# A change to a kernel

A Trainium2 kernel in raw Bass. Each change is traced through the code before it is run; then its result is given, and at the end why.

## The inputs

From the reference program:

~~~python
D_MODEL = 1024
BATCH = 1
SEQ = 256
DEPTH = 1
CHUNK = 64
HEAD_DIM = 64
N_HEADS_SB = 4
N_HEADS_CH = 8
CONV_CH = 256
CONV_WIDTH = 3
N_PREV_CHUNKS = 8
BAND = (N_PREV_CHUNKS + 1) * CHUNK
REL_CLIP = 128
Q_BLOCK = 128
D_SB = N_HEADS_SB * HEAD_DIM
D_CH = N_HEADS_CH * HEAD_DIM
D_MIX = D_SB + D_CH + CONV_CH
D_IN = 3 * D_SB + 3 * D_CH + 3 * CONV_CH
N_OUT_GROUPS = D_MIX // HEAD_DIM
D_FF = ((8 * D_MODEL // 3 + 255) // 256) * 256
EPS = 1e-6
GMLP_WIDTH = 768
GMLP_GROUPS = 4
GMLP_GROUP_DIM = GMLP_WIDTH // GMLP_GROUPS
GMLP_CHUNK = 128
HEADS_PER_GROUP = 4
DILATED_GROUPS = ((128, 1), (512, 4), (2048, 16))
N_ATTN_GROUPS = 3
N_ATTN_HEADS = N_ATTN_GROUPS * HEADS_PER_GROUP
ATTN_WIDTH = N_ATTN_HEADS * HEAD_DIM
ATTN_OUT_WIDTH = HEADS_PER_GROUP * HEAD_DIM
ATTN_BLOCK = 128
ROPE_THETA = 500000.0
ROT_DIM = HEAD_DIM // 4
N_BRANCHES = 2
IN_WIDTH = 2 * GMLP_WIDTH + 3 * ATTN_WIDTH + N_BRANCHES * D_MODEL
D_FF_2 = 2816
_drawn_inputs = setup_inputs
def setup_inputs(seed=0):
    out = dict(first_inputs(seed))
    for name, value in second_inputs(seed + 1).items():
        if name != "x":
            out[name + "_2"] = value
    return out
def setup_inputs(seed=0):
    import zlib
    import numpy as np
    out = dict(_drawn_inputs(seed))
    spreads = {}
    factors = {'q_norm_w': 4.219,
     'k_norm_w': 5.337,
     'out_norm_w': 3.388,
     'ffn_norm_w': 4.665,
     'mix_norm_g_2': 7.198,
     'gmlp_norm_g_2': 27.676,
     'ffn_norm_g_2': 16.537,
     'conv_b_2': 47.222,
     'final_norm_g_2': 8.111,
     'b_spatial_2': 3.419}
    for name, (base, spread) in spreads.items():
        noise = np.random.default_rng([zlib.crc32(name.encode()), seed]).standard_normal(out[name].shape)
        drawn = base * np.exp(spread * noise) if base else spread * noise
        out[name] = __import__('jax').numpy.asarray(drawn.astype(out[name].dtype))
    for name, factor in factors.items():
        out[name] = (out[name] * factor).astype(out[name].dtype)
    return out
~~~

## The kernel

This version passes the check below. Parts that the changes do not touch are left out, as marked.

~~~python
from contextlib import ExitStack
import numpy as np
import concourse.bass as bass
from concourse import mybir
F32 = mybir.dt.float32
F32R = mybir.dt.float32r
I32 = mybir.dt.int32
ALU = mybir.AluOpType
ACT = mybir.ActivationFunctionType
AX = mybir.AxisListType
P = 128
T = 256
TT = T // P
# ... lines 14 to 28 left out
FF_STEPS = D_FF // UF
GMLP = 768
# ... lines 31 to 44 left out
JOBS2 += [("v01", "p", (12, 13)), ("vg", "p", (14, 3)), ("gv", "p", (4, 5))]
# ... lines 46 to 58 left out
U_IN2 = U_DOWN1 + FF_STEPS
U_WB = U_IN2 + len(IN2)
# ... lines 61 to 137 left out
for _name, _, _ in JOBS2:
    END_UNIT[BANKS2[_name][-1], ("in2", _name)] = U_IN2 + end2(_name)
END_UNIT.update({(3, ("out1", 3)): U_FF1 - 1, (WB_BANKS[3], ("wb", 3)): U_WB, (7, ("wa", 3)): U_OUT2 - 1,
                 (7, ("down1", 7)): U_IN2 - 1, (7, ("down2", 3)): N_UNITS - 2, (0, ("rest2", 0)): N_UNITS - 1})
# ... lines 142 to 163 left out
def build(nc, A, out):
    with ExitStack() as ctx:
        def sb(name, shape, dt=F32, scope=ctx):
            return scope.enter_context(nc.sbuf_tensor(name, shape, dt))
# ... lines 168 to 186 left out
        after = sb("after", [P, P], F32R)
# ... lines 188 to 230 left out
        vg = sb("vg", [P, TT, GMLP], scope=s2)
# ... lines 232 to 263 left out
        unit_hi, unit_lo, unit_used = sem("unit_hi"), sem("unit_lo"), sem("unit_used")
# ... lines 265 to 288 left out
        rope_in, rope_ready, q2_ready = sem("rope_in"), sem("rope_ready"), sem("q2_ready")
        s2_max, s2_exp, p2_normed = sem("s2_max"), sem("s2_exp"), sem("p2_normed")
        gates_done = sem("gates_done")
        gv_sq, gv_root, gv_normed, gv_act = sem("gv_sq"), sem("gv_root"), sem("gv_normed"), sem("gv_act")
# ... lines 293 to 314 left out
        def freed(eng, b, what):
            eng.wait_ge(psum_free[b], use(b, what) + 1)
# ... lines 317 to 410 left out
        def _(act):
# ... lines 412 to 416 left out
            def split(u):
                if u >= N_UNITS:
                    return
                s = u % RING
                act.wait_ge(unit_loaded[s], 16 * (u // RING) + 16)
                if u >= RING:
                    act.wait_ge(unit_used, u - RING + 1)
                act.copy(whi[s][:], raw[s][:]).then_inc(unit_hi, 1)
# ... lines 425 to 668 left out
            def gate_act_of(blk, i):
                act.wait_ge(gate_in, 1 + FF_STEPS * blk + i)
                act.activation(ga[:], ga[:], (ACT.Silu, ACT.Gelu)[blk]).then_inc(gate_act, 1)
# ... lines 672 to 674 left out
            def ff(blk, U, n):
# ... lines 676 to 682 left out
                                             scale=col("conv2", c + 2))
                    ins.then_inc(gate_tap, 1)
                for i in range(FF_STEPS):
                    split(U + 2 * i + 2)
                    if i == 0:
                        squares_high(n)
                    if i > 0:
                        gate_act_of(blk, i - 1)
                    full(act, 0, (gate, i))
                    act.copy(side[:], psum[:, 0:2, T:2 * T]).then_inc(gate_side, 1)
                    if i > 0:
                        ff_high(blk, i - 1)
                    split(U + 2 * i + 3)
                    if blk == 1 and i > 0:
                        newest_tap(i)
                    full(act, 2, (up, i))
                    act.copy(us[:], psum[:, 2:4, T:2 * T]).then_inc(up_side, 1)
                    if i == 0:
                        root(n)
                        if blk == 1:
                            newest_tap(0)
                    if (blk, i) == (0, 7):
                        act.wait_ge(rope_in, 2)
                        act.activation(rope[:, 4:6, :], rope[:, 2:4, :], ACT.Sin).then_inc(rope_ready, 1)
                    if blk == 1 and i == 0:
                        act.dma_start(final_gain[:], A["final_gain"]).then_inc(gain_loaded, 16)
                    if blk == 1 and 2 <= i < 6:
                        j = i - 2
                        full(act, 4 + j, ("xt", j))
                        act.copy(xt[:, j % 2, j // 2 * WIDE:(j // 2 + 1) * WIDE], bank[4 + j][:]).then_inc(psum_free[4 + j], 1)
                gate_act_of(blk, FF_STEPS - 1)
                ff_high(blk, FF_STEPS - 1)
            act.dma_start(wsp[:], A["wsp"]).then_inc(wsp_loaded, 16)
            act.dma_start(bsp[:], A["bsp"]).then_inc(bsp_loaded, 16)
            ff(0, U_FF1, 1)
            for u in range(U_DOWN1, U_IN2):
                split(u + 2)
                if u == U_IN2 - 1:
                    root_table()
                tiles_of(u, U_DOWN1, FF_K, "down1", 0, "mix_norm", hh)
            def u_gelu(j):
                act.wait_ge(gu_in, 3 + j)
                act.activation(uT[:, 2 * j:2 * j + 2, :], uT[:, 2 * j:2 * j + 2, :], ACT.Gelu).then_inc(u_done, 1)
            def exp2(h):
                if h == 0:
                    act.wait_ge(s2_max, 1)
                for t in range(TT):
                    c = slice(0, P) if t == 0 else slice(P, 3 * P)
                    ins = act.activation(S2[:, h, :, c], S2[:, h, :, c], ACT.Exp, bias=small[:, 64 + 2 * h + t:65 + 2 * h + t],
                                         accum_out=small[:, 80 + 2 * h + t:81 + 2 * h + t])
                ins.then_inc(s2_exp, 1)
            def evac_pt2(r):
                if r:
                    full(act, 7, ("o2", 0))
                for i in range(PT_BANKS):
                    w = min(4 * P, (PT_BLOCKS - 4 * i) * P)
                    full(act, 2 + i, ("pt2", r, i))
                    act.copy(PT2[:, 4 * P * i:4 * P * i + w], bank[2 + i][:, 0:w]).then_inc(psum_free[2 + i], 1)
            def yb_high(r):
                full(act, 7, ("o2", r))
                act.copy(yh[:, 6 + r, :], bank[7][:, r * T:(r + 1) * T]).then_inc(yb_hi, 1)
            for n, (name, kind, part) in enumerate(IN2):
                u = U_IN2 + n
                if n in (11, 12):
                    yb_high(n - 11)
                if n == 0:
                    squares_high(2)
                if n == 1:
                    root(2)
                split(u + 2)
                if n == 1:
                    act.wait_ge(r_ready, 2)
                if n in (3, 5, 7):
                    g = (n - 3) // 2
                    full(act, 2, ("tq", g))
                    act.activation(qT2[:, g, :, :], bank[2][:], ACT.Copy, scale=HD ** -0.5).then_inc(psum_free[2], 1)
                    full(act, 3, ("tk", g))
                    act.copy(kT2[:, g, :, :], bank[3][:]).then_inc(psum_free[3], 1)
                if n in (8, 9):
                    exp2(2 * n - 16)
# ... lines 763 to 769 stand in the diff
                    side_half(name, 0)
                    if n in (17, 21):
                        j = 1 if n == 17 else 0
                        act.wait_ge(gu_in, 1 if n == 17 else 2)
                        act.activation(gates[:, j, :, :], gates[:, j, :, :], ACT.Sigmoid).then_inc(gates_done, 1)
                    if n == 22:
                        u_gelu(0)
                        u_gelu(1)
                    side_half(name, 1)
                if part == 1:
                    if name.startswith("qk"):
                        evac_pair(2, name, lambda t: qk2[:, t, :])
                    elif name == "v01":
                        evac_pair(2, name, lambda t: v2[:, t, 0:WIDE])
                    elif name == "vg":
                        for t in range(TT):
                            full(act, t, ("in2", name))
                            act.activation(v2[:, t, WIDE:ATT], bank[t][:, 0:UF], ACT.Copy, scale=rcol[:, t:t + 1])
                            act.activation(vg[:, t, 0:UF], bank[t][:, UF:WIDE], ACT.Copy, scale=rcol[:, t:t + 1])\
# ... lines 789 to 796 stand in the diff
                act.copy(yh[:, 2 * j:2 * j + 2, :], uT[:, 2 * j:2 * j + 2, :]).then_inc(ya_hi, 1)
            split(U_WA + 1)
            split(U_WA + 2)
            split(U_OUT2)
            for b in range(4):
                if b == 2:
                    split(U_OUT2 + 1)
                act.wait_ge(merged, b + 1)
                for k in ((slice(2 * b, 2 * b + 2),) if b < 3 else (slice(6, 7), slice(7, 8))):
                    act.copy(mh[:, k, :], gates[:, 0, k, :]).then_inc(m_hi, 1)
            root_table()
            for u in range(U_OUT2, U_FF2 - 2):
                f = 2 * (u - U_OUT2)
                split(u + 2)
                for g in range(max(f - 1, 0), f + 1):
                    out2_tile(g)
                    out2_square(g)
            split(U_FF2)
            split(U_FF2 + 1)
            for g in range(3, 6):
                out2_tile(g)
            for g in range(3, 6):
                out2_square(g)
            for g in range(6, KT):
                out2_tile(g)
                out2_square(g)
            ff(1, U_FF2, 3)
            def final_square(j):
                t, c = j % 2, slice(j // 2 * WIDE, (j // 2 + 1) * WIDE)
                freed(act, 4 + j, ("down2", j))
                act.activation((ga, ua, us, side)[j][:].rearrange("p j t -> p (j t)"), xt[:, t, c], ACT.Square,
                               accum_out=ss[:, j:j + 1]).then_inc(final_sq, 1)
            for u in range(U_DOWN2, N_UNITS):
                split(u + 2)
                if u == U_DOWN2 + 6:
                    final_square(0)
                    final_square(1)
                    root_table()
            def final_out(t):
                act.wait_ge(final_part, t + 1)
                act.wait_ge(final_sq, 3 + 2 * t)
                act.activation(root_out[:, t:t + 1], ss[:, 2 + t:3 + t], ACT.Sqrt, bias=root_in[:, t:t + 1],
                               scale=1.0 / D).then_inc(final_root, 1)
                act.wait_ge(final_r, t + 1)
                for c in ACT_PIECES:
                    act.activation(xg[:, t, c], xg[:, t, c], ACT.Copy, scale=root_out[:, t:t + 1]).then_inc(rest_ready, 1)
                for i, c in enumerate(ACT_PIECES):
                    act.wait_ge(rest_ready, len(ACT_PIECES) * t + i + 1)
                    act.dma_start(out[:, t, c], xg[:, t, c]).then_inc(stored, 16)
            final_square(2)
            final_out(0)
            scr = side[:].rearrange("p j t -> p (j t)")
            freed(act, 1, ("rest2", 1))
            act.activation(scr[:, 0:CUT], xt[:, 1, WIDE:WIDE + CUT], ACT.Square, accum_out=ss_part).then_inc(final_sq, 1)
            freed(act, 0, ("rest2", 0))
            act.activation(scr[:, CUT:WIDE], xt[:, 1, WIDE + CUT:D], ACT.Square, accum_out=ss[:, 3:4]).then_inc(final_sq, 1)
            final_out(1)
        @block.vector
        def _(dve):
            n_order = [0]
            def done(ins):
                n_order[0] += 1
                ins.then_inc(dve_order, 1)
                dve.wait_ge(dve_order, n_order[0])
            def split(u):
                if u >= N_UNITS:
                    return
                s = u % RING
                dve.wait_ge(unit_hi, u + 1)
                dve.tensor_tensor(wlo[s][:], raw[s][:], whi[s][:], ALU.subtract).then_inc(unit_lo, 1)
            def split_piece(q):
                u, a, b = PIECES[q]
                s = u % RING
                if q == 0:
                    dve.wait_ge(first_hi, 1)
                elif b == UNIT:
                    dve.wait_ge(unit_hi, u + 1)
                else:
                    dve.wait_ge(piece_hi, pieces_before(u) + a // (b - a))
                dve.tensor_tensor(wlo[s][:, a:b], raw[s][:, a:b], whi[s][:, a:b], ALU.subtract)\
# ... lines 877 to 1240 left out
            for u in range(U_DOWN1, U_IN2):
                split(u + 2)
                tiles_of(u, U_DOWN1, FF_K, "down1", 8, "mix_norm", 2, hh, hl)
            def rope_heads(g):
                v = qk2[:].rearrange("p t (h d) -> p t h d", d=HD)
                lo_, up_ = v[:, :, :, 0:ROT // 2], v[:, :, :, ROT // 2:ROT]
                sin = bc(rope[:, 4, :].rearrange("p (t j) -> p t j", t=TT), 2, 2 * HG)
                cos = bc(rope[:, 5, :].rearrange("p (t j) -> p t j", t=TT), 2, 2 * HG)
                m = [rtmp[:, k, :].rearrange("p (t h j) -> p t h j", t=TT, h=2 * HG) for k in range(4)]
                dve.tensor_tensor(m[0], lo_, cos, ALU.mult)
                dve.tensor_tensor(m[1], up_, sin, ALU.mult)
                dve.tensor_tensor(m[2], lo_, sin, ALU.mult)
                done(dve.tensor_tensor(m[3], up_, cos, ALU.mult))
                dve.tensor_tensor(lo_, m[0], m[1], ALU.subtract)
                dve.tensor_tensor(up_, m[2], m[3], ALU.add).then_inc(q2_ready, 1)
            def max2(g):
                if g == 0:
                    dve.wait_ge(masks2_done, 1)
                for h in range(HG):
                    full(dve, 4 + h, ("s2", g, h))
                    for t in range(TT):
                        c, m = slice(0, P) if t == 0 else slice(P, 3 * P), 6 * h + 3 * t + g
                        ins = dve.tensor_tensor_reduce(S2[:, h, g, c], bank[4 + h][:, c], mask2[:, g, c], 1.0, -3e38,
                                                       ALU.add, ALU.max, small[:, m:m + 1])
                    ins.then_inc(psum_free[4 + h], 1)
                if g == NG - 1:
                    for h in range(HG):
                        freed(dve, 4 + h, ("s2", g, h))
                    dve.tensor_reduce(small[:, 64:64 + 2 * HG],
                                      small[:, 0:2 * HG * NG].rearrange("p (q g) -> p q g", g=NG), AX.X, ALU.max,
                                      negate=True).then_inc(s2_max, 1)
            def norm2(r):
                dve.wait_ge(s2_exp, 2 * r + 2)
                d = small[:, 80 + 4 * r:84 + 4 * r]
                done(dve.reciprocal(d, d))
                for h in (2 * r, 2 * r + 1):
                    for t in range(TT):
                        c = slice(0, P) if t == 0 else slice(P, 3 * P)
                        ins = dve.tensor_scalar(S2[:, h, :, c], S2[:, h, :, c], small[:, 80 + 2 * h + t:81 + 2 * h + t], None,
                                                ALU.mult)
                    ins.then_inc(p2_normed, 1)
            def yb_low(r):
                dve.wait_ge(yb_hi, r + 1)
                dve.tensor_tensor(yl[:, 6 + r, :], bank[7][:, r * T:(r + 1) * T], yh[:, 6 + r, :], ALU.subtract)\
                   .then_inc(psum_free[7], 1)
            mixed = qT2[:].rearrange("p g r t -> p (g r) t")
            def mix_out(b):
                full(dve, 4 + b, ("mix", b))
                for j in range(2):
                    f = 2 * b + j
                    ins = dve.scalar_tensor_tensor(mixed[:, f, :].rearrange("p (c t) -> p c t", c=TT),
                                                   bank[4 + b][:, j * T:(j + 1) * T].rearrange("p (c t) -> p c t", c=TT),
                                                   col("gmlp_norm", f), bc(bsp[:, f, :], 1, TT), ALU.mult, ALU.add)
                ins.then_inc(psum_free[4 + b], 1)
            def ya_product(j):
                freed(dve, 4 + j, ("mix", j))
                dve.wait_ge(u_done, j + 1)
                dve.tensor_tensor(uT[:, 2 * j:2 * j + 2, :], uT[:, 2 * j:2 * j + 2, :], mixed[:, 2 * j:2 * j + 2, :],
                                  ALU.mult).then_inc(ya_ready, 1)
            def gate_evac(j):
                ins = evac_two(f"gate{j}", gates[:, 1 if j < 4 else 0, 2 * (j % 4):2 * (j % 4) + 2, :])
                if j % 4 == 3:
                    ins.then_inc(gu_in, 1)
            def gu_evac(j):
                evac_two(f"gu{j}", uT[:, 2 * j:2 * j + 2, :]).then_inc(gu_in, 1)
            for n in range(len(IN2)):
                if n in (2, 4, 6):
                    for b in range(2):
                        freed(dve, b, ("in2", f"qk{n // 2 - 1}"))
                    rope_heads(n // 2 - 1)
                if n in (11, 12):
                    yb_low(n - 11)
                if 13 <= n < 21:
                    gate_evac(n - 13)
                if n > 20:
                    gu_evac(n - 21)
                if n in (5, 7, 8):
                    max2((5, 7, 8).index(n))
                if n in (9, 10):
                    norm2(n - 9)
                if n == 0:
# ... lines 1322 to 1344 stand in the diff
                if n == 22:
                    ya_product(0)
            gu_evac(2)
            ya_product(1)
            ya_product(2)
            for b in range(3):
                dve.wait_ge(ya_hi, b + 1)
                dve.tensor_tensor(yl[:, 2 * b:2 * b + 2, :], uT[:, 2 * b:2 * b + 2, :], yh[:, 2 * b:2 * b + 2, :],
                                  ALU.subtract).then_inc(ya_lo, 1)
            split(U_WA + 1)
            split(U_WA + 2)
            dve.wait_ge(gates_done, 1)
            for i, b in enumerate(WB_BANKS):
                full(dve, b, ("wb", i))
                dve.tensor_tensor(gates[:, 1, 2 * i:2 * i + 2, :], gates[:, 1, 2 * i:2 * i + 2, :], bank[b][:],
                                  ALU.mult).then_inc(psum_free[b], 1)
                freed(dve, b, ("wb", i))
            def merge(b):
                g0 = gates[:, 0, 2 * b:2 * b + 2, :]
                full(dve, 4 + b, ("wa", b))
                dve.tensor_tensor(g0, g0, bank[4 + b][:], ALU.mult).then_inc(psum_free[4 + b], 1)
                freed(dve, 4 + b, ("wa", b))
                dve.tensor_tensor(g0, g0, gates[:, 1, 2 * b:2 * b + 2, :], ALU.add).then_inc(merged, 1)
            def merged_low(b):
                for i, k in enumerate((slice(2 * b, 2 * b + 2),) if b < 3 else (slice(6, 7), slice(7, 8))):
                    dve.wait_ge(m_hi, b + i + 1)
                    dve.tensor_tensor(ml[:, k, :], gates[:, 0, k, :], mh[:, k, :], ALU.subtract).then_inc(m_lo, 1)
            dve.wait_ge(gates_done, 2)
            merge(0)
            split(U_OUT2)
            merge(1)
            merged_low(0)
            merge(2)
            merged_low(1)
            merged_low(2)
            split(U_OUT2 + 1)
            merge(3)
            merged_low(3)
            for u in range(U_OUT2, U_FF2 - 2):
                f = 2 * (u - U_OUT2)
                if f:
                    out2_tile(f - 1)
                    gather(16, f - 2)
                split(u + 2)
                if f:
                    out2_low(f - 1)
                out2_tile(f)
                if f:
                    gather(16, f - 1)
                out2_low(f)
            out2_tile(3)
            gather(16, 2)
            out2_tile(4)
            out2_tile(5)
            split(U_FF2)
            out2_tile(6)
            split(U_FF2 + 1)
            out2_tile(7)
            for f in range(3, KT):
                out2_low(f)
            for f in range(3, KT):
                gather(16, f)
            done(dve.memset(ac[:, :, 0:2], 0.0))
            ff(1, U_FF2, 3)
            def final_add(j):
                t, c = j % 2, slice(j // 2 * WIDE, (j // 2 + 1) * WIDE)
                full(dve, 4 + j, ("down2", j))
                freed(dve, 4 + j, ("xt", j))
                dve.scalar_tensor_tensor(xt[:, t, c], bank[4 + j][:], rcol[:, t:t + 1], xt[:, t, c], ALU.mult, ALU.add)\
                   .then_inc(psum_free[4 + j], 1)
            def final_gained(j):
                t, c = j % 2, slice(j // 2 * WIDE, (j // 2 + 1) * WIDE)
                freed(dve, 4 + j, ("down2", j))
                return dve.tensor_tensor(xg[:, t, c], xt[:, t, c], final_gain[:, c], ALU.mult)
            for u in range(U_DOWN2, N_UNITS):
                split(u + 2)
                if u == U_DOWN2 + 6:
                    for t in range(TT):
                        final_add(t)
                    dve.wait_ge(gain_loaded, 16)
# ... lines 1425 to 1453 left out
        def _(pe):
# ... lines 1455 to 1850 left out
                                ins.then_inc(psum_full[4 + 2 * half + t], 1)
                for t in range(TT):
                    for u in (N_UNITS - 2, N_UNITS - 1):
                        if t == 0:
                            ready(u)
                        if (t, u) == (1, N_UNITS - 1):
                            break
                        for i in range(4):
                            ins = product(bank[6 + t][:], u, i, t, False, i == 3 and u == N_UNITS - 1 - t)
                    ins.then_inc(unit_used if t else psum_full[6], 1)
                for b in range(2):
                    free(pe, b, ("rest2", b))
                for i in range(4):
                    ins = product(bank[1][:, 0:CUT], N_UNITS - 1, i, 1, i == 0, i == 3, 0, CUT)
                ins.then_inc(psum_full[1], 1)
                for i in range(4):
                    ins = product(bank[0][:, 0:WIDE - CUT], N_UNITS - 1, i, 1, i == 0, i == 3, CUT, WIDE)
                ins.then_inc(unit_used, 1)
            ff(0, U_FF1, 1, hx)
            wide_units(U_DOWN1, "down1", FF_K, lambda k: G[:, k, :, :], lambda k: pe.wait_ge(g_lo, 1 + k // 2))
            def turn_p2(r):
                pe.wait_ge(p2_normed, 2 * r + 2)
                for i in range(PT_BLOCKS):
                    b, h, g, j = 2 + i // 4, 2 * r + i // 9, i % 9 // 3, i % 3
                    if i % 4 == 0:
                        free(pe, b, ("pt2", r, i // 4))
                    ins = transpose(bank[b][:, i % 4 * P:(i % 4 + 1) * P], S2[:, h, g, j * P:(j + 1) * P])
                    if i % 4 == 3 or i == PT_BLOCKS - 1:
                        ins.then_inc(psum_full[b], 1)
            def scores2(g):
                freed(pe, 2, ("tq", g))
                freed(pe, 3, ("tk", g))
                for r in range(HG // 2):
                    for t in range(TT):
                        for h in (2 * r, 2 * r + 1):
                            rows, b = slice(HD * (h % 2), HD * (h % 2) + HD), 4 + h
                            if t == 0:
                                free(pe, b, ("s2", g, h))
                                pe.matmul(bank[b][:, 0:P], qT2[rows, g, r, 0:P], kT2[rows, g, r, 0:P], start=True, stop=True)
                            else:
                                pe.matmul(bank[b][:, P:3 * P], qT2[rows, g, r, P:T], kT2[rows, g, r, :], start=True,
                                          stop=True).then_inc(psum_full[b], 1)
            def values2(r):
                for i in range(PT_BANKS):
                    freed(pe, 2 + i, ("pt2", r, i))
                free(pe, 7, ("o2", r))
                for g in range(NG):
                    for s in range(TT):
                        for i in range(2):
                            h, rows, at = 2 * r + i, slice(HD * i, HD * (i + 1)), (9 * i + 3 * g + 2 * s) * P
                            ins = pe.matmul(bank[7][rows, r * T + s * P:(r + 1) * T], v2[:, s, g * UF + h * HD:g * UF + (h + 1) * HD],
                                            PT2[:, at:at + (TT - s) * P], start=g == 0 and s == 0,
                                            stop=g == NG - 1 and s == 1, skip_group_check=True)
                ins.then_inc(psum_full[7], 1)
            for n, (name, kind, part) in enumerate(IN2):
                if kind == "p":
                    pair_unit(U_IN2 + n, 2, name, part, norm=2 if n < 2 else None)
                elif kind == "f":
                    first, last = job_unit(U_IN2 + n, name)
                    first.then_inc(psum_full[BANKS2[name][0]], 1)
                    last.then_inc(unit_used, 1)
                else:
                    narrow_unit(U_IN2 + n, 2, name)
                if n == 0:
                    stats(2)
                if n in (2, 4, 6):
                    g = n // 2 - 1
                    pe.wait_ge(q2_ready, g + 1)
                    for m, what in ((0, ("tq", g)), (1, ("tk", g))):
                        free(pe, 2 + m, what)
                        for r in range(2):
                            for t in range(TT):
                                ins = transpose(bank[2 + m][:, r * T + t * P:r * T + (t + 1) * P],
                                                qk2[:, t, m * UF + r * P:m * UF + (r + 1) * P])
                        ins.then_inc(psum_full[2 + m], 1)
                if n in (4, 6, 7):
                    scores2((4, 6, 7).index(n))
                if n == 10:
                    values2(0)
                if n in (9, 10):
# ... lines 1931 to 1937 stand in the diff
                        b2 = 4 + f // 2
                        if f % 2 == 0:
                            free(pe, b2, ("mix", f // 2))
                        for c in range(TT):
                            at = f * P
                            while at < (f + 1) * P:
                                g = at // GD
                                end = min((g + 1) * GD, (f + 1) * P)
                                lo_ = at - f * P
                                ins = pe.matmul(bank[b2][lo_:lo_ + end - at, (f % 2) * T + c * P:(f % 2) * T + (c + 1) * P],
                                                vg[:, c, at:end], wsp[:, g, :], start=True, stop=True)
                                at = end
                        if f % 2:
                            ins.then_inc(psum_full[b2], 1)
            freed(pe, 7, ("o2", 1))
            narrow_units(U_WB, WB_BANKS, "wb", 2, lambda k: yx[:, 6 + k, :, :])
            narrow_units(U_WA, (4, 5, 6, 7), "wa", GMLP // P, lambda k: yx[:, k, :, :], lambda k: pe.wait_ge(ya_lo, k // 2 + 1))
            out2_units()
            ff(1, U_FF2, 3, yx)
            down2_units()
def f_unit(w, j):
    return w[:, j * UF:(j + 1) * UF].reshape(KT, P, UF).transpose(1, 0, 2).reshape(P, UNIT)
def k_unit(w, m):
    return w[m * 2 * P:(m + 1) * 2 * P].reshape(2, P, D).transpose(1, 0, 2).reshape(P, UNIT)
def pair_units(w, blocks):
    wide = np.concatenate([w[:, j * UF:(j + 1) * UF] for j in blocks], axis=1)
    return [half.reshape(KT // 2, P, WIDE).transpose(1, 0, 2).reshape(P, UNIT) for half in (wide[:D // 2], wide[D // 2:])]
def in_units(w, jobs):
    units = []
    for _, kind, blocks in jobs:
        units += pair_units(w, blocks) if kind == "p" else [f_unit(w, j) for j in blocks]
    return units
def tile_units(w):
    n = w.shape[0] // P
    flat = w.reshape(n, P, KT, P).transpose(1, 2, 0, 3).reshape(P, n * KT * P)
    return [flat[:, u * UNIT:(u + 1) * UNIT] for u in range(n * KT // 16)]
def token_units(w):
    n = w.shape[0] // P
    flat = w.reshape(n, P, D // WIDE, WIDE).transpose(1, 2, 0, 3).reshape(P, n * D)
    return [flat[:, u * UNIT:(u + 1) * UNIT] for u in range(n * D // UNIT)]
def ff_units(gate, up):
    units = []
    for i in range(FF_STEPS):
        units += [f_unit(gate, i), f_unit(up, i)]
    return units
def as_cols(v):
    return v.reshape(-1, P).T
def kernel(**inputs):
    import concourse.bacc as bacc
    from concourse.bass_utils import run_bass_kernel_spmd
    a = {k: np.asarray(v) for k, v in inputs.items()}
    x = a["x"][0]
    w_in, w_in2 = a["w_in"][0], a["w_in_2"][0]
    units = in_units(w_in, JOBS1)
    units += [k_unit(a["w_out"][0], m) for m in OUT1]
    units += ff_units(a["w_gate"][0], a["w_up"][0]) + tile_units(a["w_down"][0])
    units += in_units(w_in2, JOBS2)
    units += tile_units(a["w_branch_b_2"][0]) + tile_units(a["w_branch_a_2"][0]) + tile_units(a["w_out_2"][0])
    d_ff2 = FF_STEPS * UF
    units += ff_units(a["w_up_2"][0][:, :d_ff2], a["w_up_2"][0][:, d_ff2:]) + token_units(a["w_down_2"][0])
    assert len(units) == N_UNITS
    conv2 = np.concatenate([a["conv_w_2"][0], a["conv_b_2"]], axis=0)
    conv2 = conv2.reshape(4, FF_STEPS, 2, P).transpose(3, 1, 2, 0).reshape(P, 8 * FF_STEPS)
    conv1 = a["conv_w"][0].reshape(3, 2, P).transpose(2, 1, 0).reshape(P, 6)
    two = lambda v: np.concatenate([v, v]).reshape(P, 1)
    cols = np.concatenate([as_cols(a["out_norm_w"][0]), as_cols(a["ffn_norm_w"][0]),
                           as_cols(a["mix_norm_g_2"][0]), as_cols(a["ffn_norm_g_2"][0]),
                           as_cols(a["gmlp_norm_g_2"][0]), two(a["q_norm_w"][0]), two(a["k_norm_w"][0]), conv1, conv2],
                          axis=1)
    p, c = np.arange(P)[:, None], np.arange(P)[None, :]
    offset = np.concatenate([p - c, P + p - c, p - c], axis=1)
    relb = a["rel_bias"][0][:, np.clip(offset, -P, P) + P].transpose(1, 0, 2)
    bsp = np.repeat(a["b_spatial_2"][0], GD, axis=0).reshape(GMLP // P, P, P).transpose(1, 0, 2)
    arrays = {
        "xT": np.concatenate([as_cols(a["attn_norm_w"][0]), x.T.reshape(KT, P, T).transpose(1, 0, 2).reshape(P, KT * T)],
                             axis=1),
        "stream": np.stack(units),
        "cols": cols,
        "relb": relb,
        "wsp": a["w_spatial_2"][0].transpose(2, 0, 1),
# ... lines 2018 to 2030 left out
~~~

## The check

Each version is built for the chip and then run in the instruction-level simulator with its race detector on. The run must end, and the outputs must be finite and agree with the reference within bounds. A version can fail by a data race, a semaphore race, a deadlock, NaN or inf, wrong values, a read of memory that it has not written, or a refusal by the build. The simulator fills memory that was never written with NaN and refuses most reads of bytes that still belong to an earlier tile.

## Change 1, to the kernel above

~~~diff
--- before.py
+++ after.py
@@ -763,7 +763,11 @@
                     exp2(2 * n - 15)
                 if n in (10, 11):
                     evac_pt2(n - 10)
-                if n == 15:
+                if n == 12:
+                    for t in range(TT):
+                        freed(act, t, ("in2", "gv"))
+                    act.activation(vg[:], vg[:], ACT.Gelu).then_inc(gv_act, 1)
+                if n == 13:
                     act.wait_ge(gv_sq, 1)
                     act.activation(small[:, 2:4], small[:, 0:2], ACT.Sqrt, bias=EPS, scale=1.0 / GMLP).then_inc(gv_root, 1)
                 if kind == "f":
@@ -789,8 +793,6 @@
                                .then_inc(psum_free[t], 1)
                     elif name == "gv":
                         evac_pair(2, name, lambda t: vg[:, t, UF:GMLP])
-                if n == 13:
-                    act.activation(vg[:], vg[:], ACT.Gelu).then_inc(gv_act, 1)
             u_gelu(2)
             for j in range(3):
                 act.wait_ge(ya_ready, j + 1)
@@ -1322,23 +1324,23 @@
                     squares_low(2)
                 if n == 1:
                     rms(2, tokens=True)
-                split(U_IN2 + n + 2)
-                if n == 1:
-                    dve.wait_ge(rope_ready, 1)
-                if n == 14:
+                if n == 13:
                     dve.wait_ge(gv_act, 1)
                     s_scr = S2[:, 0, :, :].rearrange("p g c -> p (g c)")[:, 0:GMLP]
                     done(dve.tensor_tensor_reduce(s_scr, vg[:, 0, :], vg[:, 0, :], 1.0, 0.0, ALU.mult, ALU.add,
                                                   small[:, 0:1]))
                     dve.tensor_tensor_reduce(s_scr, vg[:, 1, :], vg[:, 1, :], 1.0, 0.0, ALU.mult, ALU.add,
                                              small[:, 1:2]).then_inc(gv_sq, 1)
-                if n == 15:
+                if n == 14:
                     dve.wait_ge(gv_root, 1)
                     done(dve.reciprocal(small[:, 2:4], small[:, 2:4]))
                     for t in range(TT):
                         dve.tensor_scalar(vg[:, t, :], vg[:, t, :], small[:, 2 + t:3 + t], None, ALU.mult)\
                            .then_inc(gv_normed, 1)
-                if n == 18:
+                split(U_IN2 + n + 2)
+                if n == 1:
+                    dve.wait_ge(rope_ready, 1)
+                if n == 15:
                     dve.wait_ge(bsp_loaded, 16)
                     for b in range(3):
                         mix_out(b)
@@ -1931,7 +1933,7 @@
                     turn_p2(n - 9)
                 if n == 11:
                     values2(1)
-                if n == 17:
+                if n == 14:
                     pe.wait_ge(gv_normed, TT)
                     pe.wait_ge(wsp_masked, 1)
                     for f in range(GMLP // P):
~~~

### Trace

1. Hunks in diff order.
 - ACT: Gelu on `vg` moves from the end of n=13 to n=12, behind two `freed(act, t, ("in2", "gv"))` waits. Sqrt on `small[:, 2:4]` moves from n=15 to n=13.
 - ACT: the old Gelu lines are removed.
 - DVE: sums of squares move from n=14 to 13, reciprocal and scaling from 15 to 14; both now stand before `split(U_IN2 + n + 2)`. `mix_out` moves from 18 to 15, after the split. Touches `S2` head 0, `small`, `vg`, `qT2`.
 - PE: the mixing matmuls into banks 4 to 6 move from n=17 to 14.

2. Positions of jobs. `rope_heads(n // 2 - 1)` at 2, 4, 6 puts qk0 to qk2 at n=0..5. `JOBS2 +=` then gives v01 at 6, 7, vg at 8, 9 and gv at 10, 11. `gate_evac(n - 13)` puts gate0 at 12 and gate7 at 19; gu0 to gu2 are 20 to 22.

3. Is `vg` complete at ACT n=12? Columns 0:256 come from `vg[:, t, 0:UF]` at n=9, whose increment is `psum_free[t]`. Columns 256:768 come from `evac_pair(2, name, lambda t: vg[:, t, UF:GMLP])` at n=11. The new Gelu waits for `use + 1` on banks 0 and 1, which follows both writes. The body of `evac_pair` is left out, but DVE uses the same `freed` form for the qk jobs before reading `qk2`. PE's gv products need the splits issued at n=8 and 9 and nothing that ACT issues after n=11, so the wait can be met.

4. Does the handshake form a cycle? ACT n=12 raises `gv_act` before its gate0 side halves. DVE n=13 first runs `gate_evac(0)`, which depends on PE n=12 and ACT n=12; then it meets `gv_act` and raises `gv_sq`. ACT n=13 has issued its `split` and then waits for `gv_sq`, ahead of gate1's side halves. DVE n=13 needs none of gate1, so this closes.

5. DVE n=14 runs `gate_evac(1)`. ACT can supply gate1's side halves after Sqrt and `gv_root`; nothing in Sqrt needs DVE n=14. Then `gv_root` is 1, and two scalings take `gv_normed` to 2 = TT.

6. PE n=14 runs its own unit first, from splits at n=12, then waits for `gv_normed` 2. Could DVE's later split be what PE lacks? At n=13 the split for unit 15 follows the sums, and at n=14 the one for unit 16 follows scaling. PE reaches unit 15 only after mixing, and DVE n=14 needs PE through gate1 (n=13) only. No loop. ACT's `unit_used` condition for unit 15 concerns an older ring unit; RING is left out.

7. Scratch `s_scr` overwrites `S2` head 0, columns up to 768 of 3*384 = 1152. PE transposes it in `turn_p2(0)` at n=9. Is that read finished? ACT `evac_pt2(0)` waits for every pt2 bank at n=10, before the Gelu whose completion DVE awaits. Ordered through `gv_act`.

8. `small[:, 0:4]`: the last other reader is DVE's max reduction at n=8, earlier on that queue with its result long awaited through `s2_max`. Sqrt waits for `gv_sq`; its predecessor sum is under `done`. The reciprocal is also under `done` before its use as a scalar, which is needed since the Trainium skill's VectorE page says DRAIN does not protect a same-engine read after write.

9. PE n=14 writes banks 4, 5, 6. `values2(1)` at n=11 already waited for the last pt2 evacuation there, and `free(pe, b2, ("mix", f // 2))` guards each. Do gate3 to gate5, now after mix, use these banks? The bank table is left out and the diff leaves it alone, so that order cannot be checked here. No printed line puts a gate in 4 to 6.

10. `wsp_masked` and `bsp_loaded`: bsp is loaded by ACT before `ff(0, ...)`; the mask's writer is left out, and none of the printed IN2 loop lines raises it, so no moved line carries it.

11. `mix_out` at DVE n=15 writes `qT2` over queries that PE read in `scores2(2)` at n=7. DVE's `full(dve, 4 + h, ("s2", g, h))` at n=8 saw those matmuls end. PE filled banks 4 to 6 at n=14, so each `full` is reachable. `ya_product(0)` at n=22 still follows, guarded by `freed(dve, 4 + j, ("mix", j))`.

12. At n=1 `rms`, `split` and the `rope_ready` wait keep their order. Arithmetic is unchanged.

13. Riskiest is the earlier Gelu over freshly evacuated `vg`; `freed(act, t, ("in2", "gv"))` closes it. The residual doubt is the unseen bank table for mix against the gates. The forecast is a pass.

Verdict before the run: it passes the check (chance of passing: 84 in 100).

### Result

The version passed the check. It also gave the right result on a Trainium2 chip.

## Why change 1 passed

A near version failed with a data race:

~~~text
RaceCondition: Single-core race (core 0)
READ(vg) without proper synchronization with prior op WRITE(vg) which is Activation instruction #287, but this READ is only synchronized with Activation instructions through #285.
Prior Instruction I-957 : ACT Activation wait:S[unit_used]>=61 out=[dt.float32@vg_set+1024:[[1536, 128], [1, 512]]] in=[dt.float32@psum_set+512:[[4096, 128], [1, 512]], 0, dt.float32@rcol_set+1:[[2, 128], [1, 1]], 0] func=ActivationFunctionType.Copy  update:S[psum_free1]++1
Current Instruction I-963 : ACT Activation out=[dt.float32@vg_set:[[1536, 128], [1, 1536]]] in=[dt.float32@vg_set:[[1536, 128], [1, 1536]], 0, 1, 0] func=ActivationFunctionType.Gelu  update:S[gv_act]++1
~~~

From that version to this one:

~~~diff
--- before.py
+++ after.py
@@ -765,4 +765,6 @@
                     evac_pt2(n - 10)
                 if n == 12:
+                    for t in range(TT):
+                        freed(act, t, ("in2", "gv"))
                     act.activation(vg[:], vg[:], ACT.Gelu).then_inc(gv_act, 1)
                 if n == 13:
~~~

The likeliest break is the earlier Gelu, `act.activation(vg[:], vg[:], ACT.Gelu)` at n=12, which reads all of `vg` soon after the gv evacuation at n=11 wrote its last columns on the same engine.

The near version lacks the two lines `for t in range(TT):` and `freed(act, t, ("in2", "gv"))`. Its message names the pair: I-957 is the copy from PSUM bank 1 into `vg`, 512 wide from element 1024 (t=1, column 256), which increments `psum_free1`. I-963 is the Gelu, which carries no wait and is ordered only through Activation #285, while the write is #287. `freed` waits on `psum_free[b]` for `use(b, what) + 1`, the count that copy raises, so the Gelu starts after both gv copies complete.

The rule comes from the message: issue order on ScalarE does not order a read after a write. The Trainium skill's VectorE page says this for VectorE and for a ScalarE accumulator output used as the next `scale`; no page printed measures this plain copy pair.

In the kernel before the change the Gelu stood at the end of n=13, after the side halves of n=12 and n=13. Their waits likely covered the copies, but those bodies are left out.

The trace in hindsight. Step 3 decided it: the gv copies at n=11 finish the columns 256:768, and the two `freed` waits on banks 0 and 1 order the Gelu after them. The near version's race is exactly that hazard. Steps 4 and 6 recount correctly: unit 15's split is issued at n=13, unit 16's at n=14, and no cycle forms. Step 9 left open the bank table for the gates against the mix, step 10 the writer of `wsp_masked`, and step 6 RING; the simulator pass settles that none of them fails the check, and the chip result was also right.

To carry over. When an in-place activation is moved closer to the ScalarE copies that fill its buffer, check that a wait or an explicit drain still covers those copies, here the wait on `psum_free` for the gv job in each bank, because queue order did not satisfy the race detector.
